# A change to a kernel

A Trainium2 kernel in raw Bass for eight cores. Each change is traced through the code before it is run; then its result is given, and at the end why.

## The inputs

From the reference program:

~~~python
D_MODEL = 1024
BATCH = 8
SEQ = 2048
DEPTH = 1
GDN_HEADS = 8
GDN_HEAD_DIM = 128
GDN_WIDTH = GDN_HEADS * GDN_HEAD_DIM
GDN_CONV = 4
CHUNK = 64
CONV_WIDTH = 1024
SHORT_CONV = 3
MIX_WIDTH = GDN_WIDTH + CONV_WIDTH
EPS = 1e-6
PROJ_SPLITS = (
    3 * GDN_WIDTH,
    GDN_WIDTH,
    GDN_HEADS,
    GDN_HEADS,
    CONV_WIDTH,
    CONV_WIDTH,
    CONV_WIDTH,
    CONV_WIDTH,
)
PROJ_WIDTH = sum(PROJ_SPLITS)
def setup_inputs(seed: int = 0) -> dict:
    key = jax.random.key(seed)
    ks = jax.random.split(key, 12)
    f32 = jnp.float32
    x = jax.random.normal(ks[0], (BATCH, SEQ, D_MODEL), f32)
    norm_in_w = 1.0 + 0.02 * jax.random.normal(ks[1], (DEPTH, D_MODEL), f32)
    w_in = jax.random.normal(ks[2], (DEPTH, D_MODEL, PROJ_WIDTH), f32) * D_MODEL ** -0.5
    conv_qkv_w = jax.random.normal(ks[3], (DEPTH, GDN_CONV, 3 * GDN_WIDTH), f32) * GDN_CONV ** -0.5
    A_log = jnp.log(jax.random.uniform(ks[4], (DEPTH, GDN_HEADS), f32, minval=1.0, maxval=16.0))
    dt = jnp.exp(jax.random.uniform(ks[5], (DEPTH, GDN_HEADS), f32,
                                    minval=math.log(1e-3), maxval=math.log(1e-1)))
    dt_bias = dt + jnp.log(-jnp.expm1(-dt))
    gdn_norm_w = 1.0 + 0.02 * jax.random.normal(ks[6], (DEPTH, GDN_HEAD_DIM), f32)
    conv_w = jax.random.normal(ks[7], (DEPTH, SHORT_CONV, CONV_WIDTH), f32) * SHORT_CONV ** -0.5
    conv_b = 0.01 * jax.random.normal(ks[8], (DEPTH, CONV_WIDTH), f32)
    w_out = jax.random.normal(ks[9], (DEPTH, MIX_WIDTH, D_MODEL), f32) * MIX_WIDTH ** -0.5
    final_norm_w = 1.0 + 0.02 * jax.random.normal(ks[10], (D_MODEL,), f32)
    return {"x": x, "norm_in_w": norm_in_w, "w_in": w_in, "conv_qkv_w": conv_qkv_w,
            "A_log": A_log, "dt_bias": dt_bias, "gdn_norm_w": gdn_norm_w,
            "conv_w": conv_w, "conv_b": conv_b, "w_out": w_out,
            "final_norm_w": final_norm_w}
~~~

## The kernel

This version passes the check below. Parts that the changes do not touch are left out, as marked.

~~~python
import numpy as np
from contextlib import ExitStack
import concourse.bass as bass
import concourse.mybir as mybir
from concourse.bass_utils import run_bass_kernel_spmd
F32 = mybir.dt.float32
BF16 = mybir.dt.bfloat16
F32R = mybir.dt.float32r
AF = mybir.ActivationFunctionType
ALU = mybir.AluOpType
L = 2048
D = 1024
NT = 16
EPS = 1e-6
NEG = -30000.0
NH = 8
NU = NH * 4
NXT = 6
T = 20.0
PROJ = {"k": 0.0, "q": 3.2, "v": 10.8}
CONV = {"k": 6.4, "q": 8.6, "v": 17.6}
Z_AT = 14.0
TURN_K, GRAM, QQ_AT, TURN_V = 11.0, 12.0, 17.2, 26.5
WINDOW = 25.0
SOLVE, BACK, SPREAD = 21.5, 33.0, 41.0
INV = {"Q": 44.6, "QT": 45.2, "Q2": 47.6, "QU": 48.2, "Q2T": 50.2, "Q2W": 52.4, "Q4T": 53.0, "Q4W": 55.8}
SCAN, TILE = 56.0, 5.0
OUT_AT, TURN_O = 87.4, 90.0
T_CONV = NU * T + 100.0
T_OUT = T_CONV + 128 * 2.0 + 10.0
def play(*streams):
    live = []
    for s in streams:
        at = next(s, None)
        if at is not None:
            live.append([at, len(live), s])
    while live:
        first = min(live, key=lambda e: (e[0], e[1]))
        at = next(first[2], None)
        if at is None:
            live.remove(first)
        else:
            first[0] = at
# ... lines 44 to 75 left out
BANKS = bank_table()
def chain_use(k, j, i):
    u = 12 * k + 3 * j + i
    return 5 + u % 2, u // 2
class Count:
    def __init__(self, sem):
        self.sem = sem
        self.n = 0
    def up(self, instruction):
        self.n += 1
        instruction.then_inc(self.sem, 1)
        return self.n
    def wait(self, engine):
        engine.wait_ge(self.sem, self.n)
def build_nc():
    nc = bass.Bass("TRN2", target_bir_lowering=False)
    def din(name, shape):
        return nc.dram_tensor(name, list(shape), F32, kind="ExternalInput").ap()
# ... lines 94 to 111 left out
    y_d = nc.dram_tensor("y", [L, D], F32, kind="ExternalOutput").ap()
    scr_g = nc.dram_tensor("scr_g", [NU, 512], F32, kind="Internal").ap()
    scr_x = nc.dram_tensor("scr_x", [2, 128, 512], F32, kind="Internal").ap()
    scr_uv = nc.dram_tensor("scr_uv", [2, 32, 512], F32, kind="Internal").ap()
# ... lines 116 to 118 left out
    def sb(name, shape, dt=F32):
        return es.enter_context(nc.sbuf_tensor("s_" + name, list(shape), dt))
    def sbe(name, shape, dt=F32):
        return esE.enter_context(nc.sbuf_tensor("s_" + name, list(shape), dt))
    def sbg(name, shape, dt=F32):
        return esG.enter_context(nc.sbuf_tensor("s_" + name, list(shape), dt))
    def sem(name):
        return es.enter_context(nc.semaphore(name))
# ... lines 127 to 130 left out
    identb = sb("identb", [128, 128], BF16)
    ltri = sb("ltri", [128, 128])
    ones = sb("ones", [128, 128])
    mneg = sb("mneg", [128, 128])
    offm = sb("offm", [128, 128])
    diagm = sb("diagm", [128, 128])
    id16 = sb("id16", [32, 16, 16])
# ... lines 138 to 147 left out
    PB = [es.enter_context(nc.psum_tensor(f"p_pb{i}", [128, 512], F32)) for i in range(8)]
# ... lines 149 to 160 left out
    AQ = sbg("AQ", [128, 4, 4, 128], F32R)
    Xoff = sbg("Xoff", [128, 2, 4, 128], F32R)
    Q1, Q1T, Q2, Q2T, Q4T = (sbg(n, [128, 4, 128], F32R) for n in ("Q1", "Q1T", "Q2", "Q2T", "Q4T"))
# ... lines 164 to 167 left out
    gc = sbg("gc", [128, 8, NT])
# ... lines 169 to 174 left out
    Grow = [sbg(f"Grow{i}", [128, 512]) for i in range(2)]
    td = sbg("td", [128, 512])
# ... lines 177 to 182 left out
    pk = sbg("pk", [128, NT])
    sk = sbg("sk", [128, NT])
    eq = sbg("eq", [128, NT])
    so = sbg("so", [128, NT])
    mo = sbg("mo", [128, NT])
    ro = sbg("ro", [128, NT])
    junk2 = sbg("junk2", [128, 4, 128])
    junk4 = sbg("junk4", [128, 4, 128])
    Xf = sbg("Xf", [128, 4, 128], F32R)
    Xb = sbg("Xb", [32, 16, 16])
    Uw = sbg("Uw", [32, 16, 16])
    tw = sbg("tw", [32, 16, 16])
    UVb = sbg("UVb", [32, 16, 2, 16])
    UVc = sbg("UVc", [128, 4, 2, 16])
    UV = sbg("UV", [128, 2, 4, 128], F32R)
    W = [sbg(f"W{i}", [128, 4, 128], F32R) for i in range(2)]
    Ks = [sbg(f"Ks{i}", [128, 4, 128], F32R) for i in range(4)]
    zt = [sbg(f"zt{i}", [128, 128], F32R) for i in range(2)]
    yv = [sbg(f"yv{i}", [128, 128], F32R) for i in range(2)]
    Sst = [sbg(f"S{i}", [128, 128], F32R) for i in range(2)]
    Ob = [sbg(f"Ob{i}", [128, 4, 128]) for i in range(2)]
    ob = [sbg(f"ob{i}", [128, 4, 128], BF16) for i in range(2)]
    esG.close()
    mixC = sb("mixC", [128, 8, L], BF16)
    Csb = [sb(f"Csb{i}", [128, 512]) for i in range(2)]
    xp3 = sb("xp3", [128, 514])
    acc3 = [sb(f"acc3{i}", [128, 512]) for i in range(2)]
    szc = [sb(f"szc{i}", [128, 512]) for i in range(2)]
    Bsb = [sb(f"Bsb{i}", [128, 512]) for i in range(2)]
    wo = sb("wo", [128, 16, D], BF16)
    fnwb = sb("fnwb", [128, D])
# ... lines 214 to 216 left out
    yt = [sb(f"yt{i}", [128, D]) for i in range(3)]
    st3 = sb("st3", [128, NT, 4])
    id_in, nw_in, c_sp, c_pool = sem("id_in"), sem("nw_in"), sem("c_sp"), sem("c_pool")
    x_in = [sem(f"x_in{i}") for i in range(NXT)]
    w_in = [sem(f"w_in{i}") for i in range(2)]
    wo_in = [sem(f"wo_in{i}") for i in range(4)]
    fn_in = sem("fn_in")
    xr_in = [sem(f"xr_in{i}") for i in range(3)]
    y_out = [sem(f"y_out{i}") for i in range(3)]
    g_out, x_out, xb_in, uv_out, uv_in = (sem(n) for n in ("g_out", "x_out", "xb_in", "uv_out", "uv_in"))
    gr_in = [sem(f"gr_in{i}") for i in range(2)]
    idb_ok, idr_ok, ones_ok, ea_ok = (sem(n) for n in ("idb_ok", "idr_ok", "ones_ok", "ea_ok"))
    sq1_ok, ms1_ok, rs1_ok, hb_ok, hp_full, hTa_ok, hTd_ok = (
        sem(n) for n in ("sq1_ok", "ms1_ok", "rs1_ok", "hb_ok", "hp_full", "hTa_ok", "hTd_ok"))
    bg_mm, bg_ok, beta_ok, dt_ok, sp_ok, g3_ok, gc_mm, gc_ok, gt_mm, gt_ok, ec_all, nec_ok, dl_ok, ed_all = (
        sem(n) for n in ("bg_mm", "bg_ok", "beta_ok", "dt_ok", "sp_ok", "g3_ok", "gc_mm", "gc_ok", "gt_mm", "gt_ok",
                         "ec_all", "nec_ok", "dl_ok", "ed_all"))
    full = [sem(f"b{i}_full") for i in range(8)]
    read = [sem(f"b{i}_read") for i in range(8)]
    tail_ok, dg_ok = sem("tail_ok"), sem("dg_ok")
    td_ok, dm_ok, ec_ok, qc_ok, nk_ok, pk_ok, sk_ok, xoff_ok, uvb_ok, uv_ok, s0_ok, osq_ok, mo_ok, ro_ok, ob_ok = (
        sem(n) for n in ("td_ok", "dm_ok", "ec_ok", "qc_ok", "nk_ok", "pk_ok", "sk_ok", "xoff_ok", "uvb_ok", "uv_ok", "s0_ok",
                         "osq_ok", "mo_ok", "ro_ok", "ob_ok"))
    xp30_ok, acc3_ok, mixc_ok, sq3_ok, ms3_ok, rs3_ok, y_ok = (
        sem(n) for n in ("xp30_ok", "acc3_ok", "mixc_ok", "sq3_ok", "ms3_ok", "rs3_ok", "y_ok"))
    own_act, own_dve, own_pool = sem("own_act"), sem("own_dve"), sem("own_pool")
    N_SP = 16 * 11
    N_POOL = 16
    def blk(tb):
        return slice(tb * 512, (tb + 1) * 512)
    def tok(t):
        return slice(t * 128, (t + 1) * 128)
    def bank(key):
        return PB[BANKS[key][0]]
    def wait_full(h, key):
        b, i = BANKS[key]
        h.wait_ge(full[b], i + 1)
    def wait_read(h, key):
        b, i = BANKS[key]
        h.wait_ge(read[b], i + 1)
    def wait_free(h, key):
        b, i = BANKS[key]
        if i:
            h.wait_ge(read[b], i)
    def filled(key, instruction):
        instruction.then_inc(full[BANKS[key][0]], 1)
    def taken(key, instruction):
        instruction.then_inc(read[BANKS[key][0]], 1)
    def wait_chain_full(h, k, j, i):
        b, c = chain_use(k, j, i)
        h.wait_ge(full[b], c + 1)
    def wait_chain_read(h, k, j, i):
        b, c = chain_use(k, j, i)
        h.wait_ge(read[b], c + 1)
    def wait_chain_free(h, k, j, i):
        b, c = chain_use(k, j, i)
        if c:
            h.wait_ge(read[b], c)
    def wait_state(h, k, j):
        if k % 4 == 0 and j == 0:
            h.wait_ge(s0_ok, k // 4 + 1)
        elif j:
            wait_chain_read(h, k, j - 1, 2)
        else:
            wait_chain_read(h, k - 1, 3, 2)
    with nc.Block() as block:
        @block.sync
        def _(sp):
            sp.dma_start(out=ident[:], in_=ident_d).then_inc(id_in, 16)
            for t in range(NXT):
                sp.dma_start(out=xt[t][:], in_=x_d[tok(t), :]).then_inc(x_in[t], 16)
                if t == 0:
                    sp.dma_start(out=nwb[:], in_=nw_d.partition_broadcast(128)).then_inc(nw_in, 16)
            for out, in_ in ((ltri[:], ltri_d), (mneg[:], mneg_d), (offm[:], offm_d), (diagm[:], diagm_d),
                             (id16[:].rearrange("p a b -> p (a b)"), id16_d), (gnw[:], gnw_d), (cqw[:], cqw_d), (cw[:], cw_d),
                             (cb[:], cb_d), (alog[:], alog_d.partition_broadcast(128)),
                             (dtb[:], dtb_d.partition_broadcast(128))):
                sp.dma_start(out=out, in_=in_).then_inc(c_sp, 16)
            for t in range(NXT, NT):
                sp.wait_ge(hb_ok, t - NXT + 1)
                sp.dma_start(out=xt[t % NXT][:], in_=x_d[tok(t), :]).then_inc(x_in[t % NXT], 16)
            sp.wait_ge(gt_ok, 1)
            sp.dma_start(out=scr_g.rearrange("n (t k) -> (n t) k", t=4), in_=gT[:]).then_inc(g_out, 16)
            sp.wait_ge(g_out, 16)
            def decay_rows(n):
                if n >= 2:
                    yield T * (n - 2) + WINDOW + 1.0
                    sp.wait_ge(ec_ok, n - 1)
                else:
                    yield T * (n - 3)
                sp.dma_start(out=Grow[n % 2][:], in_=scr_g[n:n + 1, :].partition_broadcast(128)).then_inc(gr_in[n % 2], 16)
            def blocks(n):
                s = n % 2
                yield T * n + 16.8
                wait_read(sp, ("G0", n))
                wait_read(sp, ("G1", n))
                sp.dma_start(out=scr_x[s], in_=Xf[:].rearrange("p t n -> p (t n)").bitcast(F32)).then_inc(x_out, 16)
                yield T * n + 18.8
                sp.wait_ge(x_out, 16 * (n + 1))
                for t in range(4):
                    diag = bass.AP(scr_x.tensor, s * 65536 + t * 128, [[16 * 512 + 16, 8], [512, 16], [1, 16]])
                    sp.dma_start(out=Xb[t * 8:(t + 1) * 8], in_=diag).then_inc(xb_in, 16)
                yield T * n + BACK + 0.1
                sp.wait_ge(uvb_ok, n + 1)
                sp.dma_start(out=scr_uv[s], in_=UVb[:].rearrange("p a u b -> p (a u b)")).then_inc(uv_out, 16)
                yield T * n + BACK + 2.2
                sp.wait_ge(uv_out, 16 * (n + 1))
                if n:
                    sp.wait_ge(uv_ok, 2 * n)
                rows = bass.AP(scr_uv.tensor, s * 16384, [[32, 128], [4096, 4], [1, 32]])
                sp.dma_start(out=UVc[:].rearrange("p t u b -> p t (u b)"), in_=rows).then_inc(uv_in, 16)
            play(*[f(n) for n in range(NU) for f in (decay_rows, blocks)])
            wait_read(sp, ("TU", NU - 1))
            sp.dma_start(out=fnwb[:], in_=fnw_d.partition_broadcast(128)).then_inc(fn_in, 16)
            for t in range(2):
                sp.dma_start(out=xr[t][:], in_=x_d[tok(t), :]).then_inc(xr_in[t], 16)
            for t in range(NT):
                if t + 2 < NT:
                    if t + 2 >= 3:
                        wait_read(sp, ("o0", t - 1))
                        wait_read(sp, ("o1", t - 1))
                    sp.dma_start(out=xr[(t + 2) % 3][:], in_=x_d[tok(t + 2), :]).then_inc(xr_in[(t + 2) % 3], 16)
                sp.wait_ge(y_ok, t + 1)
                sp.dma_start(out=y_d[tok(t), :], in_=yt[t % 3][:]).then_inc(y_out[t % 3], 16)
            for i in range(3):
                sp.wait_ge(y_out[i], 16 * len(range(i, NT, 3)))
        @block.gpsimd
        def _(pool):
# ... lines 345 to 347 left out
            def load_w(n):
                if 2 <= n <= NH + 1:
                    wait_full(pool, ("Z", 4 * (n - 2) + 3))
                elif n > NH + 1:
                    wait_full(pool, ("c3", 4 * (n - 2 - NH) + 3))
                pool.dma_start(out=wbuf[n % 2][:], in_=wsg_d[n].rearrange("(c p) n -> p c n", p=128)).then_inc(
                    w_in[n % 2], 16)
            def taps(hd, s):
                g = "qkv".index(s) * 8 + hd
                for j in range(4):
                    i = pool.tensor_scalar(out=dg[s][:, j, :], in0=ident[:], scalar1=cqw[:, j * 24 + g:j * 24 + g + 1],
                                           scalar2=1.0, op0=ALU.mult, op1=ALU.mult)
                i.then_inc(dg_ok, 1)
            def heads(n):
                for s in "kqv":
                    yield T * n + CONV[s] + 2.4
                    wait_full(pool, ("C" + s, n))
                    if n % 4 == 3:
                        pool.memset(xp[s][:, 0:3].bitcast(F32), 0.0).then_inc(tail_ok, 1)
                        if n + 1 < NU:
                            taps(n // 4 + 1, s)
                    else:
                        pool.tensor_copy(out=xp[s][:, 0:3], in_=xp[s][:, 512:515].bitcast(F32)).then_inc(tail_ok, 1)
            def weights(n):
                yield T * n + 18.5
                if n % 4 == 3:
                    load_w(n // 4 + 2)
            def decay_matrix(n):
                hd, tg = divmod(n, 4)
                yield T * (n - 1) + 11.4
                pool.wait_ge(gr_in[n % 2], 16 * (n // 2 + 1))
                if n:
                    pool.wait_ge(dm_ok, n)
                else:
                    pool.wait_ge(gc_ok, 2)
                    pool.wait_ge(c_sp, N_SP)
                own.up(pool.tensor_tensor(out=td[:].rearrange("p (t n) -> p t n", t=4),
                                          in0=Grow[n % 2][:].rearrange("p (t n) -> p t n", t=4),
                                          in1=gc[:, hd, 4 * tg:4 * tg + 4].unsqueeze(2).to_broadcast([128, 4, 128]),
                                          op=ALU.subtract))
                yield T * (n - 1) + 11.5
                own.wait(pool)
                pool.tensor_tensor(out=td[:].rearrange("p (t n) -> p t n", t=4), in0=td[:].rearrange("p (t n) -> p t n", t=4),
                                   in1=mneg[:].unsqueeze(1).to_broadcast([128, 4, 128]), op=ALU.add).then_inc(td_ok, 1)
            def gram(n):
                if n % 4 == 0:
                    yield T * n + SCAN - 0.9
                    if n:
                        wait_chain_read(pool, n - 1, 3, 2)
                    pool.memset(Sst[0][:].bitcast(F32), 0.0).then_inc(s0_ok, 1)
            def parts(n):
                yield T * n + 16.7
                wait_read(pool, ("G0", n))
                wait_read(pool, ("G1", n))
                if n >= 2:
                    wait_full(pool, ("QT", n - 2))
                pool.tensor_tensor(out=Xoff[:, n % 2, :, :], in0=Xf[:].bitcast(F32),
                                   in1=offm[:].unsqueeze(1).to_broadcast([128, 4, 128]), op=ALU.mult).then_inc(xoff_ok, 1)
                yield T * n + SOLVE
                if n:
                    pool.wait_ge(uv_out, 16 * n)
                own.up(pool.tensor_copy(out=Uw[:], in_=id16[:]))
                pool.wait_ge(xb_in, 64 * (n + 1))
                for i in range(15, 0, -1):
                    yield T * n + SOLVE + 0.75 * (16 - i)
                    own.wait(pool)
                    own.up(pool.tensor_tensor(out=tw[:, 0:i, i:16], in0=Xb[:, 0:i, i:i + 1].to_broadcast([32, i, 16 - i]),
                                              in1=Uw[:, i:i + 1, i:16].to_broadcast([32, i, 16 - i]), op=ALU.mult))
                    own.wait(pool)
                    own.up(pool.tensor_tensor(out=Uw[:, 0:i, i:16], in0=Uw[:, 0:i, i:16], in1=tw[:, 0:i, i:16],
                                              op=ALU.subtract))
                yield T * n + BACK
                own.wait(pool)
                pool.tensor_copy(out=UVb[:, :, 0, :], in_=Uw[:])
                pool.tensor_copy(out=UVb[:, :, 1, :], in_=Uw[:].rearrange("p a b -> p b a")).then_inc(uvb_ok, 1)
            def decayed(n):
                yield T * n + WINDOW + 2.5
                pool.wait_ge(ec_ok, n + 1)
                wait_read(pool, ("Cq", n))
                if n >= 3:
                    pool.wait_ge(full[7], n - 2)
                pool.tensor_tensor(out=qc[n % 3][:], in0=kq[:, n % 4, 1, :].bitcast(F32), in1=Ec[:],
                                   op=ALU.mult).then_inc(qc_ok, 1)
            load_w(0)
            load_w(1)
            pool.wait_ge(c_sp, N_SP)
            pool.wait_ge(id_in, 16)
            for s in "kqv":
                taps(0, s)
                pool.memset(xp[s][:, 0:3].bitcast(F32), 0.0).then_inc(tail_ok, 1)
            play(*[f(n) for n in range(NU) for f in (heads, weights, decay_matrix, gram, parts, decayed)])
            wait_read(pool, ("TU", NU - 1))
            for q4 in range(4):
                pool.dma_start(out=wo[:, q4 * 4:(q4 + 1) * 4, :],
                               in_=wout_d.rearrange("(g p) n -> p g n", p=128)[:, q4 * 4:(q4 + 1) * 4, :]).then_inc(
                    wo_in[q4], 16)
            for c in range(8):
                if c + 2 < 8 and c >= 0:
                    pass
                if c:
# ... lines 448 to 451 left out
                for tb in range(4):
# ... lines 453 to 457 left out
                    wait_read(pool, ("c3", n))
                    own.wait(pool)
                    pool.tensor_tensor(out=mixC[:, c, blk(tb)], in0=acc3[a][:], in1=szc[a][:],
                                       op=ALU.mult).then_inc(mixc_ok, 1)
        @block.tensor
        def _(pe):
# ... lines 464 to 482 left out
            def decays():
                g3f = g3[:].rearrange("p h t -> p (h t)")
                yield 3.0
                pe.wait_ge(c_sp, N_SP)
                pe.wait_ge(ones_ok, 1)
                pe.wait_ge(g3_ok, 8)
                pe.matmul(PB[6][:, 0:128], lhsT=ltri[:], rhs=g3f, start=True, stop=True)
                pe.matmul(PB[6][:, 128:256], lhsT=ones[:], rhs=g3f, start=True, stop=True).then_inc(gc_mm, 1)
                yield 6.0
                pe.wait_ge(gc_ok, 2)
                pe.transpose(out=PB[7][:, 0:128], in_=gc[:].rearrange("p h t -> p (h t)"), identity=ident[:]).then_inc(gt_mm, 1)
            def project(n):
# ... lines 495 to 497 left out
                def projection(s):
                    key = ("P" + s, n)
                    for c in range(8):
                        yield T * n + PROJ[s] + 0.4 * c
                        if c == 0:
                            if s == "k" and tb == 0:
                                pe.wait_ge(w_in[hd % 2], 16 * (hd // 2 + 1))
                            wait_free(pe, key)
                        i = pe.matmul(bank(key)[:, :], lhsT=w[:, c, col[s]:col[s] + 128], rhs=hT[:, c, blk(tb)],
                                      start=(c == 0), stop=(c == 7))
                    filled(key, i)
                def conv(s):
                    key = ("C" + s, n)
                    for j in range(4):
                        yield T * n + CONV[s] + 0.55 * j
                        if j == 0:
                            pe.wait_ge(dg_ok, 3 * hd + "kqv".index(s) + 1)
                            pe.wait_ge(tail_ok, 3 * n + "kqv".index(s) + 1)
                            wait_read(pe, ("P" + s, n))
                            wait_free(pe, key)
                        i = pe.matmul(bank(key)[:, :], lhsT=dg[s][:, j, :], rhs=xp[s][:, j:j + 512], start=(j == 0), stop=(j == 3))
                    filled(key, i)
# ... lines 520 to 534 left out
            def gram(n):
                r = n % 4
                yield T * n + TURN_K
                key = ("KT", n)
                wait_read(pe, ("Ck", n))
                wait_free(pe, key)
                for j in range(4):
                    i = pe.matmul(bank(key)[:, tok(j)], lhsT=kq[:, r, 0, tok(j)], rhs=identr[:], start=True, stop=True)
                filled(key, i)
                for half in range(2):
                    yield T * n + GRAM + 0.4 * half
                    key = ("G%d" % half, n)
                    if half == 0:
                        wait_read(pe, ("Cq", n))
                    wait_free(pe, key)
                    for jj in range(2):
                        j = tok(2 * half + jj)
                        i = pe.matmul(bank(key)[:, jj * 256:(jj + 1) * 256].rearrange("p (a n) -> p a n", a=2),
                                      lhsT=kq[:, r, 0, j], rhs=kq[:, r, :, j], start=True, stop=True)
                    filled(key, i)
                yield T * n + QQ_AT
                key = ("QQ", n)
                wait_free(pe, key)
                for j in range(4):
                    i = pe.matmul(bank(key)[:, tok(j)], lhsT=kq[:, r, 1, tok(j)], rhs=kq[:, r, 1, tok(j)], start=True, stop=True)
                filled(key, i)
                yield T * n + TURN_V
                key = ("VT", n)
                wait_read(pe, ("Cv", n))
                wait_free(pe, key)
                for j in range(4):
                    i = pe.matmul(bank(key)[:, tok(j)], lhsT=vT[:, tok(j)], rhs=identr[:], start=True, stop=True)
                filled(key, i)
            def invert(n):
                u, v, xo, w = UV[:, 0, :, :], UV[:, 1, :, :], Xoff[:, n % 2, :, :], W[n % 2]
                def four(name, left, right):
                    wait_free(pe, (name, n))
                    for j in range(4):
                        i = pe.matmul(bank((name, n))[:, tok(j)], lhsT=left[:, j, :], rhs=right[:, j, :], start=True, stop=True)
                    filled((name, n), i)
# ... lines 575 to 589 left out
                yield T * n + INV["Q2W"]
                wait_read(pe, ("QU", n))
                wait_read(pe, ("Q2T", n))
                four("Q2W", Q2T, w)
                yield T * n + INV["Q4T"]
                wait_read(pe, ("Q2", n))
                four("Q4T", Q2, Q2T)
                yield T * n + INV["Q4W"]
                wait_read(pe, ("Q2W", n))
                wait_read(pe, ("Q4T", n))
                four("Q4W", Q4T, w)
            def scan(n):
                r = n % 4
                for j in range(4):
# ... lines 604 to 609 left out
                    wait_chain_free(pe, n, j, 0)
                    pe.matmul(PB[b][:, 0:128], lhsT=kq[:, r, 0, tok(j)], rhs=s[:], start=True, stop=True).then_inc(full[b], 1)
                    yield at + 1.5
                    b, _ = chain_use(n, j, 1)
                    wait_chain_read(pe, n, j, 0)
                    if j == 0:
                        wait_read(pe, ("Q4W", n))
                    wait_chain_free(pe, n, j, 1)
                    pe.matmul(PB[b][:, 0:128], lhsT=W[n % 2][:, j, :], rhs=zt[j % 2][:], start=True, stop=True).then_inc(full[b], 1)
                    yield at + 3.0
                    b, _ = chain_use(n, j, 2)
                    wait_chain_read(pe, n, j, 1)
                    wait_chain_free(pe, n, j, 2)
                    pe.matmul(PB[b][:, 0:128], lhsT=Ks[r][:, j, :], rhs=yv[j % 2][:], start=True, stop=True).then_inc(full[b], 1)
                    yield at + 3.3
                    if j == 0:
                        pe.wait_ge(qc_ok, n + 1)
                        if n:
                            pe.wait_ge(read[7], n)
                    pe.matmul(PB[7][:, tok(j)], lhsT=qc[n % 3][:, tok(j)], rhs=s[:], start=True, stop=False)
                    i = pe.matmul(PB[7][:, tok(j)], lhsT=AQ[:, r, j, :], rhs=yv[j % 2][:], start=False, stop=True)
                i.then_inc(full[7], 1)
            def turn(n):
                yield T * n + TURN_O
                key = ("TU", n)
                pv = bank(key)[:, 0:256].bitcast(BF16)
                pe.wait_ge(ob_ok, n + 1)
                wait_free(pe, key)
                for j in range(4):
                    i = pe.transpose(out=pv[:, tok(j)], in_=ob[n % 2][:, j, :], identity=identb[:])
                filled(key, i)
            play(decays(), *[f(n) for n in range(NU) for f in (project, gram, invert, scan, turn)])
            for c in range(8):
                n = NH + c
                pe.wait_ge(w_in[n % 2], 16 * (n // 2 + 1))
                for tb in range(4):
                    for i4, col in enumerate((128, 256, 0, 384)):
                        key = ("c%d" % i4, 4 * c + tb)
                        wait_free(pe, key)
# ... lines 649 to 652 left out
            for t in range(NT):
                if t == 0:
                    wait_read(pe, ("TU", NU - 1))
                if t % 4 == 0:
                    pe.wait_ge(mixc_ok, 28 + t // 4 + 1)
# ... lines 658 to 667 left out
        def _(act):
            own = Count(own_act)
            def squares(t):
                act.wait_ge(x_in[t % NXT], 16 * (t // NXT + 1))
                act.activation(out=junk[:], in_=xt[t % NXT][:], func=AF.Square, accum_out=st1[:, t, 0:1]).then_inc(sq1_ok, 1)
                act.wait_ge(ms1_ok, t + 1)
                own.up(act.activation(out=st1[:, t, 2:3], in_=st1[:, t, 1:2], func=AF.Ln))
                own.wait(act)
                act.activation(out=st1[:, t, 3:4], in_=st1[:, t, 2:3], func=AF.Exp, scale=-0.5).then_inc(rs1_ok, 1)
            def turned_in(t):
                pv = PB[t % 2][:, :].bitcast(BF16).rearrange("p (c n) -> p c n", c=8)
                act.wait_ge(hp_full, t + 1)
                act.copy(out=hT[:, 0:4, tok(t)], in_=pv[:, 0:4, :]).then_inc(hTa_ok, 1)
            squares(0)
            squares(1)
# ... lines 683 to 687 left out
            turned_in(NT - 1)
            act.wait_ge(c_sp, N_SP)
            act.activation(out=nexpA[:], in_=alog[:], func=AF.Exp).then_inc(ea_ok, 1)
            act.wait_ge(bg_mm, 1)
            act.copy(out=bg[:].rearrange("p t n -> p (t n)"), in_=PB[5][:, 0:256]).then_inc(bg_ok, 1)
            act.wait_ge(dt_ok, 8)
            own.up(act.activation(out=tmpb[:], in_=tmpb[:], func=AF.Exp))
# ... lines 695 to 712 left out
            def project(n):
                r = n % 4
                def shifted(s):
                    wait_full(act, ("P" + s, n))
                    if n:
                        act.wait_ge(tail_ok, 3 * n + "kqv".index(s) + 1)
                    taken(("P" + s, n), act.copy(out=xp[s][:, 3:515], in_=bank(("P" + s, n))[:, :]))
# ... lines 720 to 737 left out
                if n >= 4:
                    act.wait_ge(ob_ok, n - 3)
                taken(("Z", n), act.activation(out=zs[:, 4 * r:4 * r + 4, :].rearrange("p a n -> p (a n)"),
                                               in_=bank(("Z", n))[:, :], func=AF.Silu))
# ... lines 742 to 746 left out
            def window(n):
# ... lines 748 to 756 left out
                if 0 <= n < NU:
                    own.wait(act)
                    act.activation(out=sk[:, h], in_=sk[:, h], func=AF.Exp, scale=0.5).then_inc(sk_ok, 1)
                if n >= 3:
                    own.wait(act)
                    act.activation(out=ro[:, o], in_=ro[:, o], func=AF.Exp, scale=-0.5).then_inc(ro_ok, 1)
                if n + 1 < NU:
                    act.wait_ge(td_ok, n + 2)
                    if n >= 1:
                        wait_read(act, ("G1", n - 1))
                    act.activation(out=Dm[(n + 1) % 2][:], in_=td[:], func=AF.Exp).then_inc(dm_ok, 1)
                if 0 <= n < NU:
                    act.wait_ge(gr_in[n % 2], 16 * (n // 2 + 1))
                    if n:
                        act.wait_ge(qc_ok, n)
                    act.activation(out=Ec[:], in_=Grow[n % 2][:], func=AF.Exp).then_inc(ec_ok, 1)
            def invert(n):
                for name, tile, at in (("Q", Q1, INV["Q"] + 0.8), ("QT", Q1T, INV["QT"] + 0.8), ("Q2", Q2, INV["Q2"] + 0.8),
                                       ("Q2T", Q2T, INV["Q2T"] + 0.7), ("Q4T", Q4T, INV["Q4T"] + 0.7)):
                    yield T * n + at
                    wait_full(act, (name, n))
                    taken((name, n), act.copy(out=tile[:].rearrange("p t n -> p (t n)"), in_=bank((name, n))[:, :]))
            def scan(n):
                r = n % 4
                for j in range(4):
                    yield T * n + SCAN + TILE * j + 2.1
                    b, _ = chain_use(n, j, 1)
                    wait_chain_full(act, n, j, 1)
                    act.wait_ge(pk_ok, n + 1)
                    act.mul(out=yv[j % 2][:], in_=PB[b][:, 0:128], mul=pk[:, 4 * r + j:4 * r + j + 1]).then_inc(read[b], 1)
                yield T * n + SCAN + 20.0
                act.wait_ge(read[7], n + 1)
                for j in range(4):
                    act.activation(out=junk2[:, j, :], in_=Ob[n % 2][:, j, :], func=AF.Square,
                                   accum_out=so[:, 4 * r + j:4 * r + j + 1]).then_inc(osq_ok, 1)
            def turned(n):
                hd, tg = divmod(n, 4)
                yield T * n + TURN_O + 0.6
                wait_full(act, ("TU", n))
                taken(("TU", n), act.mul(out=mixT[:, hd, blk(tg)], in_=bank(("TU", n))[:, 0:256].bitcast(BF16), mul=gnw[:, 0:1]))
            play(*[window(n) for n in range(-1, NU + 3)], *[f(n) for n in range(NU) for f in (project, invert, scan, turned)])
            for n in range(32):
                a = n % 2
# ... lines 800 to 810 left out
            for t in range(NT):
                wait_read(act, ("o0", t))
                wait_read(act, ("o1", t))
                act.activation(out=junk3[:], in_=rr[t % 2][:], func=AF.Square, accum_out=st3[:, t, 0:1]).then_inc(sq3_ok, 1)
                act.wait_ge(ms3_ok, t + 1)
                own.up(act.activation(out=st3[:, t, 2:3], in_=st3[:, t, 1:2], func=AF.Ln))
                own.wait(act)
                act.activation(out=st3[:, t, 3:4], in_=st3[:, t, 2:3], func=AF.Exp, scale=-0.5).then_inc(rs3_ok, 1)
        @block.vector
        def _(dve):
            own = Count(own_dve)
            dve.wait_ge(id_in, 16)
            dve.tensor_copy(out=identb[:], in_=ident[:]).then_inc(idb_ok, 1)
            dve.tensor_copy(out=identr[:], in_=ident[:]).then_inc(idr_ok, 1)
            def squares(t):
                dve.wait_ge(sq1_ok, t + 1)
                dve.tensor_scalar(out=st1[:, t, 1:2], in0=st1[:, t, 0:1], scalar1=1.0 / D, scalar2=EPS, op0=ALU.mult,
                                  op1=ALU.add).then_inc(ms1_ok, 1)
            def turned_in(t):
                pv = PB[t % 2][:, :].bitcast(BF16).rearrange("p (c n) -> p c n", c=8)
                dve.wait_ge(hTa_ok, t + 1)
                dve.tensor_copy(out=hT[:, 4:8, tok(t)], in_=pv[:, 4:8, :]).then_inc(hTd_ok, 1)
            squares(0)
            squares(1)
# ... lines 835 to 864 left out
            def gram(n):
# ... lines 866 to 884 left out
                own.up(dve.tensor_scalar(out=tk[:, h], in0=nk[:, h], scalar1=EPS, scalar2=None, op0=ALU.add))
                own.wait(dve)
                own.up(dve.reciprocal(out=tk[:, h], in_=tk[:, h]))
                own.wait(dve)
                dve.tensor_tensor(out=pk[:, h], in0=tk[:, h], in1=beta[:, hd, h], op=ALU.mult).then_inc(pk_ok, 1)
                for half in range(2):
                    yield T * n + GRAM + 2.3 + 0.9 * half
                    key = ("G%d" % half, n)
                    if half == 0:
                        dve.wait_ge(pk_ok, n + 1)
                        dve.wait_ge(dm_ok, n + 1)
                        if n:
                            dve.wait_ge(x_out, 16 * n)
                            dve.wait_ge(xoff_ok, n)
                        if n >= 4:
# ... lines 900 to 917 left out
                yield T * n + QQ_AT + 1.2
                wait_read(dve, key)
                own.up(dve.tensor_scalar(out=eq[:, h], in0=nq[:, h], scalar1=EPS, scalar2=128.0 * EPS, op0=ALU.add, op1=ALU.mult))
                yield T * n + TURN_V + 0.9
                key = ("VT", n)
                wait_full(dve, key)
                dve.wait_ge(sk_ok, n + 1)
                taken(key, dve.tensor_tensor(out=Vs[:, n % 3, :, :], in0=bank(key)[:, :].rearrange("p (t n) -> p t n", t=4),
                                             in1=sk[:, h].unsqueeze(2).to_broadcast([128, 4, 128]), op=ALU.mult))
            def spread(n):
                for u in (1, 0):
                    yield T * n + SPREAD + 0.7 * (1 - u)
                    dve.wait_ge(uv_in, 16 * (n + 1))
                    if n:
                        wait_read(dve, ("QU", n - 1))
                    dve.tensor_tensor(out=UV[:, u, :, :].rearrange("p t (b n) -> p t b n", b=8),
                                      in0=UVc[:, :, u, :].unsqueeze(2).to_broadcast([128, 4, 8, 16]),
                                      in1=diagm[:].rearrange("p (b n) -> p b n", b=8).unsqueeze(1).to_broadcast([128, 4, 8, 16]),
                                      op=ALU.mult).then_inc(uv_ok, 1)
            def invert(n):
                w = W[n % 2][:].rearrange("p t n -> p (t n)")
                for name in ("QU", "Q2W", "Q4W"):
                    yield T * n + INV[name] + 0.7
                    wait_full(dve, (name, n))
                    if name == "QU":
                        taken((name, n), dve.tensor_tensor(out=w, in0=UV[:, 0, :, :].rearrange("p t n -> p (t n)").bitcast(F32),
                                                           in1=bank((name, n))[:, :], op=ALU.subtract))
                    else:
                        wait_read(dve, ("QU" if name == "Q2W" else "Q2W", n))
                        taken((name, n), dve.tensor_tensor(out=w, in0=w.bitcast(F32), in1=bank((name, n))[:, :], op=ALU.add))
            def scan(n):
                hd, r = divmod(n, 4)
                h = slice(4 * r, 4 * r + 4)
                for j in range(4):
# ... lines 952 to 958 left out
                    dve.scalar_tensor_tensor(out=zt[j % 2][:], in0=PB[b][:, 0:128], scalar=nec[:, hd, t:t + 1],
                                             in1=Vs[:, n % 3, j, :].bitcast(F32), op0=ALU.mult, op1=ALU.add).then_inc(read[b], 1)
                    yield at + 3.8
                    b, _ = chain_use(n, j, 2)
                    wait_state(dve, n, j)
                    wait_chain_full(dve, n, j, 2)
                    if j:
                        wait_chain_full(dve, n, j, 2)
                    dve.scalar_tensor_tensor(out=Sst[(t + 1) % 2][:], in0=Sst[t % 2][:].bitcast(F32), scalar=egl[:, hd, t:t + 1],
                                             in1=PB[b][:, 0:128], op0=ALU.mult, op1=ALU.add).then_inc(read[b], 1)
                yield T * n + SCAN + 19.2
                dve.wait_ge(full[7], n + 1)
                if n >= 2:
                    dve.wait_ge(ob_ok, n - 1)
                dve.tensor_copy(out=Ob[n % 2][:].rearrange("p t n -> p (t n)"), in_=PB[7][:, :]).then_inc(read[7], 1)
                yield T * n + SCAN + 22.5
                dve.wait_ge(osq_ok, 4 * (n + 1))
                own.wait(dve)
                dve.scalar_tensor_tensor(out=mo[:, h], in0=so[:, h], scalar=1.0 / 128, in1=eq[:, h], op0=ALU.mult,
                                         op1=ALU.add).then_inc(mo_ok, 1)
                yield T * n + OUT_AT
                dve.wait_ge(ro_ok, n + 1)
                wait_read(dve, ("Z", n))
                if n >= 2:
                    wait_full(dve, ("TU", n - 2))
                for j in range(4):
                    i = dve.scalar_tensor_tensor(out=ob[n % 2][:, j, :], in0=Ob[n % 2][:, j, :],
                                                 scalar=ro[:, 4 * r + j:4 * r + j + 1], in1=zs[:, 4 * r + j, :], op0=ALU.mult,
                                                 op1=ALU.mult)
                i.then_inc(ob_ok, 1)
            play(*[f(n) for n in range(NU) for f in (gram, spread, invert, scan)])
            for n in range(32):
                c, tb = divmod(n, 4)
                a = n % 2
                key = ("c1", n)
                wait_full(dve, key)
                wait_read(dve, ("c0", n))
                if tb == 0:
                    dve.wait_ge(xp30_ok, c + 1)
                else:
# ... lines 999 to 1005 left out
                for j in (1, 0):
                    own.wait(dve)
                    own.up(dve.scalar_tensor_tensor(out=acc3[a][:], in0=xp3[:, j:j + 512], scalar=cw[:, j * 8 + c:j * 8 + c + 1],
                                                    in1=acc3[a][:], op0=ALU.mult, op1=ALU.add))
                own.wait(dve)
                dve.tensor_copy(out=xp3[:, 0:2], in_=xp3[:, 512:514]).then_inc(acc3_ok, 1)
            dve.wait_ge(fn_in, 16)
            for t in range(NT):
# ... lines 1014 to 1020 left out
                dve.tensor_scalar(out=st3[:, t, 1:2], in0=st3[:, t, 0:1], scalar1=1.0 / D, scalar2=EPS, op0=ALU.mult,
                                  op1=ALU.add).then_inc(ms3_ok, 1)
                dve.wait_ge(rs3_ok, t + 1)
                if t >= 3:
# ... lines 1025 to 1029 left out
_NC_CACHE = {}
def _host_layout(inputs):
# ... lines 1032 to 1034 left out
    for hd in range(8):
# ... lines 1036 to 1048 left out
    mneg = np.where(i[None, :] >= i[:, None], 0.0, NEG).astype(f)
    offm = (i[None, :] // 16 > i[:, None] // 16).astype(f)
    diagm = (i[None, :] // 16 == i[:, None] // 16).astype(f)
    id16 = np.tile(np.eye(16, dtype=f).reshape(1, 256), (32, 1))
# ... lines 1053 to 1063 left out
def kernel(**inputs):
    x = np.asarray(inputs["x"], dtype=np.float32)
    common = _host_layout(inputs)
    if "nc" not in _NC_CACHE:
        _NC_CACHE["nc"] = build_nc()
    nc = _NC_CACHE["nc"]
    in_maps = [dict(common, x=np.ascontiguousarray(x[b])) for b in range(8)]
    res = run_bass_kernel_spmd(nc, in_maps, core_ids=list(range(8)))
    return np.stack([np.asarray(r["y"], dtype=np.float32) for r in res.results], axis=0)
~~~

## The check

Each version is built for the chip and then run in the instruction-level simulator with its race detector on. The run must end, and the outputs must be finite and agree with the reference within bounds. A version can fail by a data race, a semaphore race, a deadlock, NaN or inf, wrong values, a read of memory that it has not written, or a refusal by the build. The simulator fills memory that was never written with NaN and refuses most reads of bytes that still belong to an earlier tile.

## Change 1, to the kernel above

~~~diff
--- before.py
+++ after.py
@@ -22,9 +22,9 @@
 Z_AT = 14.0
 TURN_K, GRAM, QQ_AT, TURN_V = 11.0, 12.0, 17.2, 26.5
 WINDOW = 25.0
-SOLVE, BACK, SPREAD = 21.5, 33.0, 41.0
-INV = {"Q": 44.6, "QT": 45.2, "Q2": 47.6, "QU": 48.2, "Q2T": 50.2, "Q2W": 52.4, "Q4T": 53.0, "Q4W": 55.8}
-SCAN, TILE = 56.0, 5.0
+SOLVE, BACK, SPREAD = 21.5, 37.5, 45.0
+INV = {"Q": 49.1, "QT": 49.7, "Q2": 52.1, "QU": 52.7, "Q2T": 54.7, "Q2W": 56.9, "Q4T": 57.5, "Q4W": 60.3}
+SCAN, TILE = 60.0, 5.0
 OUT_AT, TURN_O = 87.4, 90.0
 T_CONV = NU * T + 100.0
 T_OUT = T_CONV + 128 * 2.0 + 10.0
@@ -189,10 +189,9 @@
     junk2 = sbg("junk2", [128, 4, 128])
     junk4 = sbg("junk4", [128, 4, 128])
     Xf = sbg("Xf", [128, 4, 128], F32R)
-    Xb = sbg("Xb", [32, 16, 16])
-    Uw = sbg("Uw", [32, 16, 16])
+    Xb = [sbg(f"Xb{i}", [32, 16, 16]) for i in range(2)]
     tw = sbg("tw", [32, 16, 16])
-    UVb = sbg("UVb", [32, 16, 2, 16])
+    UVb = [sbg(f"UVb{i}", [32, 16, 2, 16]) for i in range(2)]
     UVc = sbg("UVc", [128, 4, 2, 16])
     UV = sbg("UV", [128, 2, 4, 128], F32R)
     W = [sbg(f"W{i}", [128, 4, 128], F32R) for i in range(2)]
@@ -200,8 +199,8 @@
     zt = [sbg(f"zt{i}", [128, 128], F32R) for i in range(2)]
     yv = [sbg(f"yv{i}", [128, 128], F32R) for i in range(2)]
     Sst = [sbg(f"S{i}", [128, 128], F32R) for i in range(2)]
-    Ob = [sbg(f"Ob{i}", [128, 4, 128]) for i in range(2)]
-    ob = [sbg(f"ob{i}", [128, 4, 128], BF16) for i in range(2)]
+    Ob = sbg("Ob", [128, 4, 128])
+    ob = sbg("ob", [128, 4, 128], BF16)
     esG.close()
     mixC = sb("mixC", [128, 8, L], BF16)
     Csb = [sb(f"Csb{i}", [128, 512]) for i in range(2)]
@@ -223,7 +222,8 @@
     fn_in = sem("fn_in")
     xr_in = [sem(f"xr_in{i}") for i in range(3)]
     y_out = [sem(f"y_out{i}") for i in range(3)]
-    g_out, x_out, xb_in, uv_out, uv_in = (sem(n) for n in ("g_out", "x_out", "xb_in", "uv_out", "uv_in"))
+    g_out, x_out, uv_out, uv_in = (sem(n) for n in ("g_out", "x_out", "uv_out", "uv_in"))
+    xb_in = [sem(f"xb_in{i}") for i in range(2)]
     gr_in = [sem(f"gr_in{i}") for i in range(2)]
     idb_ok, idr_ok, ones_ok, ea_ok = (sem(n) for n in ("idb_ok", "idr_ok", "ones_ok", "ea_ok"))
     sq1_ok, ms1_ok, rs1_ok, hb_ok, hp_full, hTa_ok, hTd_ok = (
@@ -312,14 +312,16 @@
                 wait_read(sp, ("G1", n))
                 sp.dma_start(out=scr_x[s], in_=Xf[:].rearrange("p t n -> p (t n)").bitcast(F32)).then_inc(x_out, 16)
                 yield T * n + 18.8
+                if n >= 2:
+                    sp.wait_ge(uvb_ok, n - 1)
                 sp.wait_ge(x_out, 16 * (n + 1))
                 for t in range(4):
                     diag = bass.AP(scr_x.tensor, s * 65536 + t * 128, [[16 * 512 + 16, 8], [512, 16], [1, 16]])
-                    sp.dma_start(out=Xb[t * 8:(t + 1) * 8], in_=diag).then_inc(xb_in, 16)
-                yield T * n + BACK + 0.1
+                    sp.dma_start(out=Xb[s][t * 8:(t + 1) * 8], in_=diag).then_inc(xb_in[s], 16)
+                yield T * n + BACK + 1.7
                 sp.wait_ge(uvb_ok, n + 1)
-                sp.dma_start(out=scr_uv[s], in_=UVb[:].rearrange("p a u b -> p (a u b)")).then_inc(uv_out, 16)
-                yield T * n + BACK + 2.2
+                sp.dma_start(out=scr_uv[s], in_=UVb[s][:].rearrange("p a u b -> p (a u b)")).then_inc(uv_out, 16)
+                yield T * n + BACK + 4.0
                 sp.wait_ge(uv_out, 16 * (n + 1))
                 if n:
                     sp.wait_ge(uv_ok, 2 * n)
@@ -372,23 +374,6 @@
                 yield T * n + 18.5
                 if n % 4 == 3:
                     load_w(n // 4 + 2)
-            def decay_matrix(n):
-                hd, tg = divmod(n, 4)
-                yield T * (n - 1) + 11.4
-                pool.wait_ge(gr_in[n % 2], 16 * (n // 2 + 1))
-                if n:
-                    pool.wait_ge(dm_ok, n)
-                else:
-                    pool.wait_ge(gc_ok, 2)
-                    pool.wait_ge(c_sp, N_SP)
-                own.up(pool.tensor_tensor(out=td[:].rearrange("p (t n) -> p t n", t=4),
-                                          in0=Grow[n % 2][:].rearrange("p (t n) -> p t n", t=4),
-                                          in1=gc[:, hd, 4 * tg:4 * tg + 4].unsqueeze(2).to_broadcast([128, 4, 128]),
-                                          op=ALU.subtract))
-                yield T * (n - 1) + 11.5
-                own.wait(pool)
-                pool.tensor_tensor(out=td[:].rearrange("p (t n) -> p t n", t=4), in0=td[:].rearrange("p (t n) -> p t n", t=4),
-                                   in1=mneg[:].unsqueeze(1).to_broadcast([128, 4, 128]), op=ALU.add).then_inc(td_ok, 1)
             def gram(n):
                 if n % 4 == 0:
                     yield T * n + SCAN - 0.9
@@ -404,22 +389,22 @@
                 pool.tensor_tensor(out=Xoff[:, n % 2, :, :], in0=Xf[:].bitcast(F32),
                                    in1=offm[:].unsqueeze(1).to_broadcast([128, 4, 128]), op=ALU.mult).then_inc(xoff_ok, 1)
                 yield T * n + SOLVE
-                if n:
-                    pool.wait_ge(uv_out, 16 * n)
-                own.up(pool.tensor_copy(out=Uw[:], in_=id16[:]))
-                pool.wait_ge(xb_in, 64 * (n + 1))
+                x, u = Xb[n % 2], UVb[n % 2][:, :, 0, :]
+                if n >= 2:
+                    pool.wait_ge(uv_out, 16 * (n - 1))
+                own.up(pool.tensor_copy(out=u, in_=id16[:]))
+                pool.wait_ge(xb_in[n % 2], 64 * (n // 2 + 1))
                 for i in range(15, 0, -1):
-                    yield T * n + SOLVE + 0.75 * (16 - i)
+                    yield T * n + SOLVE + (16 - i)
                     own.wait(pool)
-                    own.up(pool.tensor_tensor(out=tw[:, 0:i, i:16], in0=Xb[:, 0:i, i:i + 1].to_broadcast([32, i, 16 - i]),
-                                              in1=Uw[:, i:i + 1, i:16].to_broadcast([32, i, 16 - i]), op=ALU.mult))
+                    own.up(pool.tensor_tensor(out=tw[:, 0:i, i:16], in0=x[:, 0:i, i:i + 1].to_broadcast([32, i, 16 - i]),
+                                              in1=u[:, i:i + 1, i:16].to_broadcast([32, i, 16 - i]), op=ALU.mult))
                     own.wait(pool)
-                    own.up(pool.tensor_tensor(out=Uw[:, 0:i, i:16], in0=Uw[:, 0:i, i:16], in1=tw[:, 0:i, i:16],
+                    own.up(pool.tensor_tensor(out=u[:, 0:i, i:16], in0=u[:, 0:i, i:16], in1=tw[:, 0:i, i:16],
                                               op=ALU.subtract))
                 yield T * n + BACK
                 own.wait(pool)
-                pool.tensor_copy(out=UVb[:, :, 0, :], in_=Uw[:])
-                pool.tensor_copy(out=UVb[:, :, 1, :], in_=Uw[:].rearrange("p a b -> p b a")).then_inc(uvb_ok, 1)
+                pool.tensor_copy(out=UVb[n % 2][:, :, 1, :], in_=u.rearrange("p a b -> p b a")).then_inc(uvb_ok, 1)
             def decayed(n):
                 yield T * n + WINDOW + 2.5
                 pool.wait_ge(ec_ok, n + 1)
@@ -435,7 +420,7 @@
             for s in "kqv":
                 taps(0, s)
                 pool.memset(xp[s][:, 0:3].bitcast(F32), 0.0).then_inc(tail_ok, 1)
-            play(*[f(n) for n in range(NU) for f in (heads, weights, decay_matrix, gram, parts, decayed)])
+            play(*[f(n) for n in range(NU) for f in (heads, weights, gram, parts, decayed)])
             wait_read(pool, ("TU", NU - 1))
             for q4 in range(4):
                 pool.dma_start(out=wo[:, q4 * 4:(q4 + 1) * 4, :],
@@ -636,7 +621,7 @@
                 pe.wait_ge(ob_ok, n + 1)
                 wait_free(pe, key)
                 for j in range(4):
-                    i = pe.transpose(out=pv[:, tok(j)], in_=ob[n % 2][:, j, :], identity=identb[:])
+                    i = pe.transpose(out=pv[:, tok(j)], in_=ob[:, j, :], identity=identb[:])
                 filled(key, i)
             play(decays(), *[f(n) for n in range(NU) for f in (project, gram, invert, scan, turn)])
             for c in range(8):
@@ -787,7 +772,7 @@
                 yield T * n + SCAN + 20.0
                 act.wait_ge(read[7], n + 1)
                 for j in range(4):
-                    act.activation(out=junk2[:, j, :], in_=Ob[n % 2][:, j, :], func=AF.Square,
+                    act.activation(out=junk2[:, j, :], in_=Ob[:, j, :], func=AF.Square,
                                    accum_out=so[:, 4 * r + j:4 * r + j + 1]).then_inc(osq_ok, 1)
             def turned(n):
                 hd, tg = divmod(n, 4)
@@ -924,6 +909,17 @@
                 dve.wait_ge(sk_ok, n + 1)
                 taken(key, dve.tensor_tensor(out=Vs[:, n % 3, :, :], in0=bank(key)[:, :].rearrange("p (t n) -> p t n", t=4),
                                              in1=sk[:, h].unsqueeze(2).to_broadcast([128, 4, 128]), op=ALU.mult))
+            def decay_matrix(n):
+                hd, tg = divmod(n, 4)
+                yield T * (n - 1) + 11.4
+                dve.wait_ge(gr_in[n % 2], 16 * (n // 2 + 1))
+                if n:
+                    dve.wait_ge(dm_ok, n)
+                for j in range(4):
+                    i = dve.scalar_tensor_tensor(out=td[:, tok(j)], in0=Grow[n % 2][:, tok(j)],
+                                                 scalar=gc[:, hd, 4 * tg + j:4 * tg + j + 1], in1=mneg[:], op0=ALU.subtract,
+                                                 op1=ALU.add)
+                i.then_inc(td_ok, 1)
             def spread(n):
                 for u in (1, 0):
                     yield T * n + SPREAD + 0.7 * (1 - u)
@@ -968,9 +964,9 @@
                                              in1=PB[b][:, 0:128], op0=ALU.mult, op1=ALU.add).then_inc(read[b], 1)
                 yield T * n + SCAN + 19.2
                 dve.wait_ge(full[7], n + 1)
-                if n >= 2:
-                    dve.wait_ge(ob_ok, n - 1)
-                dve.tensor_copy(out=Ob[n % 2][:].rearrange("p t n -> p (t n)"), in_=PB[7][:, :]).then_inc(read[7], 1)
+                if n:
+                    dve.wait_ge(ob_ok, n)
+                dve.tensor_copy(out=Ob[:].rearrange("p t n -> p (t n)"), in_=PB[7][:, :]).then_inc(read[7], 1)
                 yield T * n + SCAN + 22.5
                 dve.wait_ge(osq_ok, 4 * (n + 1))
                 own.wait(dve)
@@ -979,14 +975,14 @@
                 yield T * n + OUT_AT
                 dve.wait_ge(ro_ok, n + 1)
                 wait_read(dve, ("Z", n))
-                if n >= 2:
-                    wait_full(dve, ("TU", n - 2))
-                for j in range(4):
-                    i = dve.scalar_tensor_tensor(out=ob[n % 2][:, j, :], in0=Ob[n % 2][:, j, :],
+                if n:
+                    wait_full(dve, ("TU", n - 1))
+                for j in range(4):
+                    i = dve.scalar_tensor_tensor(out=ob[:, j, :], in0=Ob[:, j, :],
                                                  scalar=ro[:, 4 * r + j:4 * r + j + 1], in1=zs[:, 4 * r + j, :], op0=ALU.mult,
                                                  op1=ALU.mult)
                 i.then_inc(ob_ok, 1)
-            play(*[f(n) for n in range(NU) for f in (gram, spread, invert, scan)])
+            play(*[f(n) for n in range(NU) for f in (gram, decay_matrix, spread, invert, scan)])
             for n in range(32):
                 c, tb = divmod(n, 4)
                 a = n % 2
~~~

### Trace

1. The hunks in order.
 - Constants: BACK 33.0→37.5, SPREAD 41→45, INV +4.5, SCAN 56→60. These set the order on every queue through `play`.
 - SBUF: `Xb` and `UVb` become pairs, `Uw` goes, `Ob` and `ob` become single.
 - Semaphores: `xb_in` becomes a pair.
 - SP `blocks`: slots `[s]`, a new `uvb_ok` wait, later times.
 - Pool: `decay_matrix` removed; the solve works in `UVb[n % 2][:, :, 0, :]`, its steps 1.0 apart; one final copy.
 - PE and ACT: `ob` and `Ob` unindexed.
 - DVE: `decay_matrix` added as four `scalar_tensor_tensor`; the `Ob` and `ob` waits tightened by one unit.

2. Space. Bytes per partition: `Xb` +1024, `Uw` −1024, `UVb` +2048, `Ob` −2048, `ob` −1024. The net is −1024, so the group shrinks. One semaphore is added; the printed ones number about 100, against the 256 the Trainium skill's overview gives.

3. Do the four DMAs into `Xb[s]` overwrite data still being solved? For n=0 and 1 the slots are fresh. For n=2, `sp.wait_ge(uvb_ok, n - 1)` asks for 1, set by Pool's last copy of unit 0, whose `own.wait(pool)` follows every read of `Xb[0]`. For n=31 it asks for 30, which is unit 29, the same slot. Closed by that wait.

4. Can `xb_in[s]` mix two units? Unit 2 raises `xb_in[0]` only after `uvb_ok` 1, and Pool passed its wait for 64 before that. Unit 2 waits for 128, unit 31 for 64·16=1024 on the odd slot. All four DMAs must finish for each multiple. `scr_x[s]` is rewritten at Tn+16.8. SP's own `sp.wait_ge(uvb_ok, n + 1)` for unit n−2 falls at T(n−2)+39.2 = Tn−0.8, so the earlier scratch reads have landed. No mixing.

5. Does the solve in `UVb` race with its DMA out? At n=2, `pool.wait_ge(uv_out, 16 * (n - 1))` wants 16, unit 0's whole DMA. Could unit 1's increments fill it? SP waits for `uv_out` 16 at time 41.5, before issuing unit 1's at 59.2. At n=31 the wait is 480, unit 29. `scr_uv[s]` of unit n−2 was read by the `UVc` DMA; DVE's `spread` waited for that before raising `uv_ok`, which SP waited for (`2 * n`) at unit n−1 before issuing unit n. The buffer and the scratch are both ordered.

6. Solve arithmetic and order. i=15 runs at 22.5, i=1 at 36.5, BACK at 37.5; the next unit's start is 41.5, so two solves never share `tw`. Each multiply waits for the previous subtract, each subtract for the multiply, through `own.wait(pool)`. The identity fills all of plane 0 before i=15. Plane 1 is filled from the finished `u` and raises `uvb_ok`. `u` has row step 32 instead of 16, same shapes, and partitions start at 0. Both planes are written before SP reads them.

7. The removed Pool block carried `gc_ok` 2 and `c_sp`. Does DVE read `gc` or `mneg` early at n=0? DVE waits for `gr_in[0]` 16. That DMA follows SP's `g_out`, which follows `gt_ok`, which the names tie to `gt_mm`; PE raises `gt_mm` after `pe.wait_ge(gc_ok, 2)` and `pe.wait_ge(c_sp, N_SP)`. The lines raising `gt_ok` are left out, but `gT` holds that transpose. Both inputs are covered by the `gr_in` wait.

8. Is the new operation right? It gives (Grow − gc) + mneg per 128 columns, `scalar` being a [128,1] fp32 column. All operands start at partition 0, so the two-input quadrant hazard of the Trainium skill's VectorE page does not arise. `td_ok` rises on the fourth piece only, one per unit as ACT expects (`n + 2`); that page keeps a next op from starting until the pipe empties, and the PSUM page calls the queue strict FIFO. Overwriting `td` waits for `dm_ok` n, unit n−1's Exp. `Grow` for n+2 waits for `ec_ok` n+1; that Ec follows Dm(n+1) on ACT, which waited for `td_ok` n+2.

9. Could DVE now block in a cycle? decay(0) sits at −8.6 and needs PE's transpose at 6.0. PE before that does the two `decays` matmuls at 3.0 and the first k and q projections, these into banks on first use as far as printed. decay(1) at 11.4 needs ACT's window(−1). A middle trip, n=10, at 191.4 needs `gr_in` from SP at 186, hence `ec_ok` 9 from ACT's window(8) at 185, hence `td_ok` 10 at 171.4 and `qc_ok` 8 from Pool at 167.5. n=31 has the same distances. Every printed wait points to an earlier time.

10. `Ob` single: the copy for n at Tn+79.2 waits for `ob_ok` n, raised by DVE at Tn+67.4. ACT's squares of n−1 are covered by DVE's earlier `osq_ok` wait. `ob` single: `wait_full(dve, ("TU", n - 1))` at Tn+87.4; PE's transpose for n−1 is at Tn+70, and its reads end before that count. For n=0 neither wait is needed. No overwrite is found.

11. Later SCAN and INV. The `mo` step at 82.5 precedes ACT's window at 85, and OUT_AT at 87.4 follows it. `kq[r]`: scan(n−4)'s final products fall near Tn−1.7, before the Ck products at Tn+6.4 on the same PE queue; matmuls complete in order by the PSUM page. `W[n % 2]` was last read near Tn+36.5, its new fill is at 53.4 after QU. `Vs` is reread by DVE near Tn+16 and rewritten at 27.4. The `Sst[0]` clear at 59.1 waits for the DVE state at 58.8. UV, at Tn+45, waits for QU(n−1), read at 33.4. Q4W moves from just before the scan's first product to just after, but the W product at 61.5 still waits for its read at 61.0. None inverts.

12. The tail's tensors reuse this group. Pool and SP wait for the read of `("TU", NU - 1)`, ACT performs that read, and DVE waits for ACT's `c0`. The new layout is covered.

13. `bank_table` and parts of gram, project and window are left out, so the bank order after the shift cannot be checked. The riskiest new access is DVE's read of `gc` and `mneg` at n=0, closed by `dve.wait_ge(gr_in[n % 2], ...)` through SP and PE. The forecast is a pass, with the unseen bank table as the remaining risk.

Verdict before the run: it passes the check (chance of passing: 82 in 100).

### Result

The version passed the check. It also gave the right result on a Trainium2 chip.

## Why change 1 passed

A near version failed with a semaphore race:

~~~text
SemaphoreRace: SP (I-104) increments semaphore 125:xb_in from 64 to 80 and is not ordered after Pool (I-707)'s wait for it >= 64, which can be met by SP (I-94) (incremented it to 16), SP (I-95) (incremented it to 32), SP (I-96) (incremented it to 48), SP (I-97) (incremented it to 64) and also by SP (I-95) (incremented it to 32), SP (I-96) (incremented it to 48), SP (I-97) (incremented it to 64) and this update: on hardware the wait may pass after either.
~~~

From that version to this one:

~~~diff
--- before.py
+++ after.py
@@ -223,5 +223,6 @@
     xr_in = [sem(f"xr_in{i}") for i in range(3)]
     y_out = [sem(f"y_out{i}") for i in range(3)]
-    g_out, x_out, xb_in, uv_out, uv_in = (sem(n) for n in ("g_out", "x_out", "xb_in", "uv_out", "uv_in"))
+    g_out, x_out, uv_out, uv_in = (sem(n) for n in ("g_out", "x_out", "uv_out", "uv_in"))
+    xb_in = [sem(f"xb_in{i}") for i in range(2)]
     gr_in = [sem(f"gr_in{i}") for i in range(2)]
     idb_ok, idr_ok, ones_ok, ea_ok = (sem(n) for n in ("idb_ok", "idr_ok", "ones_ok", "ea_ok"))
@@ -317,5 +318,5 @@
                 for t in range(4):
                     diag = bass.AP(scr_x.tensor, s * 65536 + t * 128, [[16 * 512 + 16, 8], [512, 16], [1, 16]])
-                    sp.dma_start(out=Xb[s][t * 8:(t + 1) * 8], in_=diag).then_inc(xb_in, 16)
+                    sp.dma_start(out=Xb[s][t * 8:(t + 1) * 8], in_=diag).then_inc(xb_in[s], 16)
                 yield T * n + BACK + 1.7
                 sp.wait_ge(uvb_ok, n + 1)
@@ -393,5 +394,5 @@
                     pool.wait_ge(uv_out, 16 * (n - 1))
                 own.up(pool.tensor_copy(out=u, in_=id16[:]))
-                pool.wait_ge(xb_in, 64 * (n + 1))
+                pool.wait_ge(xb_in[n % 2], 64 * (n // 2 + 1))
                 for i in range(15, 0, -1):
                     yield T * n + SOLVE + (16 - i)
~~~

The place most easily broken is the load into the paired `Xb`. With BACK at 37.5, SP reaches unit 0's `sp.wait_ge(uvb_ok, n + 1)` at 39.2, after it has issued unit 1's four block DMAs at 38.8. In the kernel before the change that wait stood at 33.1, so Pool had passed unit 0's `xb_in` wait before unit 1 could raise the semaphore.

The near version already had `Xb[s]` but one `xb_in`. The message shows Pool's wait for 64 being met by SP's I-94 to I-97, or by I-95, I-96, I-97 and the next unit's I-104, in which case I-94's quarter of `Xb[0]` may not have landed. The DMA skill page states the rule: two DMAs in flight that share a semaphore can fill each other's count, hence one semaphore per slot.

Here `xb_in[s]` takes unit 1 to another semaphore. Unit 2 returns to slot 0 only after `sp.wait_ge(uvb_ok, n - 1)`, that is `uvb_ok` 1. Pool raises it after passing its wait for `64 * (n // 2 + 1)`, which is 64 for unit 0 and 128 for unit 2. The near version was not run on a chip as far as is shown.

The trace in hindsight. The forecast was right. Step 4 decided it, with step 3: increments on one slot's semaphore are two units apart and ordered by `uvb_ok`. It did not remark that unit 1's loads now precede unit 0's `uvb_ok` wait.

Step 8 is false in "that page keeps a next op from starting until the pipe empties": the VectorE page adds that a next op which is not held starts earlier, and that the DRAIN is not a data-visibility fence.

Step 7 guessed who raises `gt_ok`. Step 9's closing sentence, that every printed wait points to an earlier time, is false for its own first case: decay(0), at −8.6 in DVE's order, waits through SP's `gt_ok` and `g_out` waits for PE's transpose at 6.0; that the run ended shows that no cycle came of it. Steps 9 and 11 rested on left-out lines of `window` and `scan`, and step 13 left `bank_table` open. The simulator run ended clean with this bank order, and the chip run gave the right result.

To carry over. When a DMA destination is doubled so that the next load may be issued before the consumer's wait for the previous one, check that each slot has its own completion semaphore where two loads can be in flight, and that a semaphore's next increment is ordered after the consumer's earlier wait or after the increments which that wait counted.
